# A change to a kernel

A Trainium2 kernel in Tile. Each change is traced through the code before it is run; then its result is given, and at the end why.

## The inputs

From the reference program:

~~~python
D_MODEL = 1024
BATCH = 1
SEQ = 1024
DEPTH = 1
CHUNK = 64
PLE_DIM = 256
ROPE_THETA = 10000.0
NORM_EPS = 1e-6
GLA_HEADS = 4
GLA_WIDTH = D_MODEL // 2
GLA_DK = GLA_WIDTH // 2 // GLA_HEADS
GLA_DV = GLA_WIDTH // GLA_HEADS
GLA_GATE_RANK = 16
GLA_GATE_NORM = 16.0
DIFF_HEADS = 4
DIFF_WIDTH = D_MODEL - GLA_WIDTH
DIFF_DV = DIFF_WIDTH // DIFF_HEADS
DIFF_DQK = DIFF_DV // 2
Q_BLOCK = 128
D_FF = 256 * ((8 * D_MODEL // 3 + 255) // 256)
CONV_W = 3
IN_SIZES = (GLA_HEADS * GLA_DK, GLA_HEADS * GLA_DK, GLA_WIDTH, GLA_WIDTH, GLA_GATE_RANK,
            DIFF_WIDTH, DIFF_WIDTH, DIFF_WIDTH)
IN_COLS = sum(IN_SIZES)
kernel_name = "hymba_gla_diffattn_convffn_ple"
_first_inputs = setup_inputs
_narrow_inputs = setup_inputs
~~~

The reference program's inputs, by name, type and shape:

~~~text
x: float32 [1, 1024, 1024]
p: float32 [1, 1, 1024, 256]
positions: int32 [1, 1024]
norm_mix: float32 [1, 1024]
w_in: float32 [1, 1024, 3088]
w_a_up: float32 [1, 16, 256]
b_a: float32 [1, 256]
gla_norm: float32 [1, 512]
lam_q1: float32 [1, 64]
lam_k1: float32 [1, 64]
lam_q2: float32 [1, 64]
lam_k2: float32 [1, 64]
diff_norm: float32 [1, 512]
w_out: float32 [1, 1024, 1024]
norm_ffn: float32 [1, 1024]
w_up: float32 [1, 1024, 5632]
conv_w: float32 [1, 3, 5632]
conv_b: float32 [1, 5632]
w_down: float32 [1, 2816, 1024]
norm_ple: float32 [1, 1024]
w_ple_gate: float32 [1, 1024, 1024]
w_ple_proj: float32 [1, 256, 1024]
norm_final: float32 [1024]
~~~

## The kernel

This version passes the check below. Parts that the changes do not touch are left out, as marked.

~~~python
import heapq
from contextlib import ExitStack
import concourse.bass as bass
import concourse.tile as tile
from concourse import mybir
from concourse.masks import make_identity
from concourse._compat import with_exitstack
F32 = mybir.dt.float32
F32R = mybir.dt.float32r
I32 = mybir.dt.int32
BF16 = mybir.dt.bfloat16
AF = mybir.ActivationFunctionType
ALU = mybir.AluOpType
AX = mybir.AxisListType
PSUM = bass.MemoryType.PSUM
P = 128
# ... lines 17 to 23 stand in the diff
GLO = (0, 1)
M03 = 2
LATE = 1
EARLY = 5
PSC = 4
LASTQ = 6
WOD = 16.0
WOS = 2
SQA = 0
FILL_END = 4
ROWS = 6
PRI = [1, 2, 1, 4, 3, 2, 1, 1]
DEL = [1.5, 5.0, 4.0, 2.6]
LOW = ['wo2', 'pp', 'wpp']
T = 1024
D = 1024
KB = D // P
HALF = 512
# ... lines 42 to 44 left out
DFF = 2816
NJ = DFF // P
# ... lines 47 to 60 left out
class Line:
    def __init__(self):
        self.now, self.n = 0.0, 0
        self.free = {"A": 0.0, "V": 0.0, "G": 0.0}
        self.todo = {"A": [], "V": [], "G": []}
        self.done, self.held, self.alias = {}, {}, {}
    def op(self, eng, cols, fn, prio=2, after=(), delay=0.0, key=None):
        self.n += 1
        key = key or self.n
        o = [eng, 0.07 + cols * {"A": 0.00087, "V": 0.00104, "G": 0.0023}[eng], fn, prio, list(after), self.now + delay, key]
        self.place(o)
        return key
# ... lines 73 to 96 left out
    def mark(self, key, t):
        self.done[key] = t
        for o in self.held.pop(key, []):
            self.place(o)
    def step(self, cost):
        self.now += cost
        while self.next(self.now):
            pass
    def need(self, *keys):
        for key in keys:
            while key not in self.done:
                if not self.next(1e9):
                    raise ValueError(key)
            self.now = max(self.now, self.done[key] + 0.1)
@with_exitstack
def kernel_body(ctx: ExitStack, tc: tile.TileContext, a, out, dbg=None):
    nc = tc.nc
    act, dve, pool, pe, sp = nc.scalar, nc.vector, nc.gpsimd, nc.tensor, nc.sync
    def mm(o, l, r, start, stop):
        return pe.matmul(o, l, r, start=start, stop=stop)
    def mm3(o, lh, ll, rh, rl, start, stop):
        mm(o, lh, rh, start, False)
        mm(o, lh, rl, False, False)
        mm(o, ll, rh, False, stop)
    def split(raw, hi, lo, lo_eng=None):
        act.copy(hi, raw)
        (lo_eng or dve).tensor_sub(lo, raw, hi.bitcast(F32))
    cst = ctx.enter_context(tc.tile_pool(name="cst", bufs=1))
    dram = ctx.enter_context(tc.tile_pool(name="dram", bufs=1, space=bass.MemoryType.DRAM))
    wp = ctx.enter_context(tc.tile_pool(name="wp", bufs=2))
    xu = ctx.enter_context(tc.tile_pool(name="xu", bufs=16))
    sm = ctx.enter_context(tc.tile_pool(name="sm", bufs=3))
    def ctile(shape, dt=F32, name="c"):
        wcnt[0] += 1
        return wp.tile(shape, dt, name=f"{name}{wcnt[0]}", tag="c", bufs=2)
# ... lines 132 to 134 left out
    ones_d = ones_r.bitcast(F32)
# ... lines 136 to 151 left out
    def after(ins):
# ... lines 153 to 157 left out
    wcnt = [0]
    def xt(shape, dt=F32R):
        wcnt[0] += 1
        return xu.tile(shape, dt, name=f"xt{wcnt[0]}", tag="xu")
    def raw_tile(src, shape):
        t = wp.tile(shape, F32, name=f"raw{wcnt[0]}", tag="raw")
# ... lines 164 to 166 left out
    def load_w(src, shape, lo_eng=None, new=None):
        raw = raw_tile(src, shape)
        n = wcnt[0]
        if new is None:
            hi = wp.tile(shape, F32R, name=f"wh{n}", tag="w", bufs=8)
            lo = wp.tile(shape, F32R, name=f"wl{n}", tag="w", bufs=8)
        else:
            hi, lo = new(0), new(1)
# ... lines 175 to 180 left out
    pp_d = dram.tile([2, 4, P, 2, HALF], F32, name="pp_d")
# ... lines 182 to 184 left out
    with ExitStack() as ph:
        r1 = ph.enter_context(tc.tile_pool(name="r1", bufs=1, side="right"))
        pd = ph.enter_context(tc.tile_pool(name="pd", bufs=2, space=PSUM))
        pm = ph.enter_context(tc.tile_pool(name="pm", bufs=1, space=PSUM))
        pn = ph.enter_context(tc.tile_pool(name="pn", bufs=1, space=PSUM))
        rstd = cst.tile([P, T], F32, name="rstd")
# ... lines 191 to 213 left out
        with tc.tile_pool(name="st", bufs=1, side="right") as st:
# ... lines 215 to 228 left out
            for h in range(2):
                acc = st.tile([P, HALF], F32, name="acc", bufs=2)
                g_ps = [pb.tile([P, HALF], F32, name=f"gps{i}", tag="gv") for i in range(4)]
                for kp in range(4):
                    raw = st.tile([P, 2, HALF], F32, name="xraw", bufs=4)
                    if h == 0 and kp < FIRST:
                        wraw = wp.tile([P, 2, HALF], F32, name=f"wraw{kp}", tag="raw")
                        wcnt[0] += 1
                        hi, lo = (wp.tile([P, 2, HALF], F32R, name=f"{n}{wcnt[0]}", tag="w", bufs=8) for n in ("wh", "wl"))
# ... lines 238 to 261 left out
                    sq = st.tile([P, 2, HALF], F32, name="sq", bufs=2)
# ... lines 263 to 268 left out
                    if kp == 3:
                        ms = pm.tile([P, HALF], F32, name=f"ms{h}", tag="m")
# ... lines 271 to 327 left out
        with ExitStack() as gs:
# ... lines 329 to 365 left out
            S = [None, None]
# ... lines 367 to 409 left out
            def mix(h, hp, qf, qb, kf, kbt, kdT, dec):
# ... lines 411 to 415 left out
                    at = g.tile([P, 2, P], F32, name="at", bufs=2)
# ... lines 417 to 450 left out
                for e in range(2):
                    hd = 2 * hp + e
                    last = e == 1
                    sq = g.tile([P, HALF], F32, name="sb" if last else "gsq")
# ... lines 455 to 458 left out
                    ms = pm.tile([P, HALF], F32, name="gms", tag="m")
# ... lines 460 to 504 left out
        def yt(shape, dt=F32R):
            wcnt[0] += 1
            return yu.tile(shape, dt, name=f"yt{wcnt[0]}", tag="yu")
# ... lines 508 to 532 left out
        for hd in range(4):
            wg = load_fm(4 + hd)
            z = yt([P, T], F32)
            for h in range(2):
                cs = slice(h * HALF, (h + 1) * HALF)
                ps = fm(*wg, h)
                dve.tensor_mul(z[:, cs], ps, rstd[:, cs])
            with after(last_exp):
                last_silu = act.activation(z, z, AF.Silu)
            on = yt([P, T], F32)
            sp.dma_start(on, on_d[hd])
            dve.tensor_mul(on, on, z)
            if hd % 2 == 0:
                ogp = [[yt([P, 2, HALF]) for i in range(2)] for h in range(2)]
            for h in range(2):
                split(on[:, h * HALF:(h + 1) * HALF], ogp[h][0][:, hd % 2], ogp[h][1][:, hd % 2])
            og.append([[ogp[h][i][:, hd % 2] for i in range(2)] for h in range(2)])
        load_v(0)
        with after(last_silu):
            tab2 = act.preload_act_table_set(LN_EXP)
    pd = ctx.enter_context(tc.tile_pool(name="pd2", bufs=2, space=PSUM, reuse_waits="tile"))
    pt = ctx.enter_context(tc.tile_pool(name="pt", bufs=1, space=PSUM, reuse_waits="tile"))
    hs, U = [[], []], {}
    def hblk(h, fb):
        return hs[h][fb // 2][:, fb % 2]
    sqs = {}
    def proj2(h, sq_tile):
        hs_ = slice(h * HALF, (h + 1) * HALF)
        for q in range(4):
            hs[h].append((xt if h else yt)([P, 2, HALF], F32))
            sp.dma_start(hs[h][q], h1_d[h, q])
        for fb in range(KB):
            q, b = divmod(fb, 2)
            fs = slice(fb * P, (fb + 1) * P)
            if fb > 1:
                line.need(("h", h, fb - 2))
            ps = pd.tile([P, HALF], F32, name="psw2", tag="d")
            for k in range(4):
                mm3(ps, wo2[k][0][:, fs], wo2[k][1][:, fs], od[k][0][:, hs_], od[k][1][:, hs_], k == 0, k == 3)
                line.step(0.68)
                if k < 3:
                    yield
            def add(fb=fb, q=q, b=b, ps=ps):
                dve.tensor_add(hblk(h, fb), hblk(h, fb), ps)
                if b:
                    sp.dma_start(h2_d[h, q], hs[h][q])
# ... lines 579 to 585 stand in the diff
                if not (h and q == 3):
                    k_ = line.op("G", HALF, lambda q=q: pool.tensor_add(sqs[h, q][:, 0], sqs[h, q][:, 0], sqs[h, q][:, 1]),
                                 1, (k_,), key=("sq", h, 0) if q == 0 else None)
                    if q:
                        line.op("G", HALF, lambda q=q: pool.tensor_add(sqs[h, q][:, 0], sqs[h, q][:, 0], sqs[h, q - 1][:, 0]),
                                1, (k_, ("sq", h, q - 1)), key=("sq", h, q))
            yield
    def rooted(key, ms, rs, new):
        tmp = []
        def sqr():
            tmp.append(new())
            act.activation(tmp[0], rs, AF.Square)
        k_ = None
        for e, fn in (
                ("A", lambda: act.activation(rs, ms, AF.Ln, bias=epsc)),
                ("A", lambda: act.activation(rs, rs, AF.Exp, scale=-0.5)),
                ("A", sqr),
                ("V", lambda: dve.scalar_tensor_tensor(out=tmp[0], in0=ms, scalar=EPS, in1=tmp[0],
                                                       op0=ALU.add, op1=ALU.mult)),
                ("V", lambda: dve.scalar_tensor_tensor(out=rs, in0=tmp[0], scalar=3.0, in1=rs,
# ... lines 606 to 611 stand in the diff
    sched.enter_context(tc.manual_schedule(engines={pe.engine, act.engine, dve.engine}))
    with ExitStack() as ph:
        ap_ = ph.enter_context(tc.tile_pool(name="at1", bufs=1, side="right", reuse_waits="tile"))
        aq = ph.enter_context(tc.tile_pool(name="at2", bufs=1, side="right", reuse_waits="tile"))
        pS = ph.enter_context(tc.tile_pool(name="pS", bufs=2, space=PSUM, reuse_waits="tile"))
        po = ph.enter_context(tc.tile_pool(name="po2", bufs=1, space=PSUM, reuse_waits="tile"))
        nrow = ap_.tile([1, 2, 64], BF16, name="nrow")
# ... lines 619 to 628 stand in the diff
                sp.dma_start(raw, src)
            else:
                raw = raw_tile(src, shape)
            two = [lambda t: t[:, 0:HALF], lambda t: t[:, HALF:T]] if len(shape) == 2 else [lambda t: t[:, 0], lambda t: t[:, 1]]
            hl = []
            def do(f):
                if not hl:
                    hl.extend((new(shape), new(shape)))
                    store(*hl)
                act.copy(f(hl[0]), f(raw))
            for i, f in enumerate(two):
                mid = line.op("A", HALF, lambda f=f: do(f), prio, (wait,) if wait else (), delay + 0.5 * i)
                le, lo_ = ("G", pool) if key[0] in LOW else ("V", dve)
                line.op(le, HALF, lambda f=f: lo_.tensor_sub(f(hl[1]), f(raw), f(hl[0]).bitcast(F32)), prio, (mid,),
                        key=key if i else None)
        def diff_v_end(tb, ps):
# ... lines 645 to 652 left out
            def rest(i):
                nonlocal t
                if i == 0:
                    t = wp.tile([P, 2, HALF], F32R, name="dvt", tag="raw")
# ... lines 657 to 660 left out
                sp.dma_start(dv_d[i, tb, :, P:], t.bitcast(F32)[:, i, P:])
            a_ = line.op("A", P, lambda: first(0), 1)
            line.op("V", P, lambda: first(1), 1, (a_,), key=("v", tb))
            a_ = line.op("A", 384, lambda: rest(0), PRI[7] if tb > 5 else 1, delay=0.0 if tb < 6 else DEL[2])
            line.op("V", 384, lambda: rest(1), PRI[7] if tb > 5 else 1, (a_,), key=("e", tb))
        def score(w, hd, j, i, mp):
            qb = 2 * j + i
            W = (qb + 1) * P
            if mp == 0:
                w.append([sm.tile([P, 2], F32, name="ssum"), None])
# ... lines 671 to 695 left out
            k_ = line.op("V", W, lambda: dve.tensor_reduce(out=nb, in_=s[:, 0:W], op=ALU.max, axis=AX.X, negate=True), 2)
# ... lines 697 to 721 left out
            line.op("V", wid, lambda: dve.tensor_sub(tl[:, 0:wid], tp[:, 0:wid], th[:, 0:wid].bitcast(F32)), 0, (k_,),
                    key=("t", hd, j, kp))
# ... lines 724 to 740 left out
        def squares(hd, j, o):
            sq = ap_.tile([P, 256], F32, name="asq", tag="aon", bufs=4)
            osb = ap_.tile([P, 256], F32, name="osb", tag="aon", bufs=4)
            k_ = line.op("V", 256, lambda: dve.tensor_copy(osb, o), PRI[0], key=("o", hd, j))
# ... lines 745 to 763 left out
                    ("V", lambda: dve.scalar_tensor_tensor(out=sq, in0=ms, scalar=mlim, in1=sq,
                                                           op0=ALU.is_lt, op1=ALU.mult)),
                    ("A", lambda: act.activation(on, sq, AF.Square)),
                    ("V", lambda: dve.scalar_tensor_tensor(out=on, in0=ms, scalar=leps, in1=on,
                                                           op0=ALU.add, op1=ALU.mult)),
                    ("V", lambda: dve.scalar_tensor_tensor(out=sq, in0=on, scalar=3.0, in1=sq,
                                                           op0=ALU.subtract, op1=ALU.mult)),
# ... lines 771 to 773 left out
            line.op("V", 256, lambda: dve.tensor_sub(ol[:, oc], osb, oh[:, oc].bitcast(F32)), 3, (k_,), key=("n", hd, j))
            issued.add((hd, j))
        def load_part(h):
            load_split(a["w_ple_proj"][h], [P, 2, HALF], yt, DEL[0], lambda hi, lo: wpp.update({h: (hi, lo)}),
                       ("wpp", h), PRI[2], yt)
            load_split(a["pT"][h], [P, 2, HALF], yt, DEL[1], lambda hi, lo: pp.update({h: (hi, lo)}), ("pp", h), PRI[2],
                       wait=("wpp", h))
        def beside():
            wo = {}
            for tbs in ((0,), (1,), (2,), (3,), (4,), (5,), (6, 7)):
                line.need(*[("e", tb - 2) for tb in tbs if tb > 1])
                ps = [pd.tile([P, HALF], F32, name="pst", tag="d") for tb in tbs]
                for kb in range(KB):
                    for t_, tb in zip(ps, tbs):
                        tm(t_, dvw, tb, (kb,))
                        line.step(0.64)
                        if (tb, kb % 2) == (7, 1):
                            line.mark(("dvw", kb // 2), line.now)
# ... lines 792 to 794 left out
                        if tbs[0] == 6 and tb == 6 and kb % 2 == 0:
                            k = kb // 2
                            load_split(a["w_out"][k * P:(k + 1) * P, :], [P, D], wt, DEL[3],
                                       lambda hi, lo, k=k: wo.update({k: (hi, lo)}), ("wo", k), PRI[3], wait=("dvw", k))
                        if (kb, tb) != (KB - 1, tbs[-1]):
                            yield
                for t_, tb in zip(ps, tbs):
                    diff_v_end(tb, t_)
                yield
            line.need(*[("wo", k) for k in range(4)])
            for h in range(2):
                r = raw_tile(a["xT"][h, 0], [P, 2, HALF])
                for q in range(4):
                    for b in range(2):
                        fs = slice((2 * q + b) * P, (2 * q + b + 1) * P)
                        ps = pd.tile([P, HALF], F32, name="psw", tag="d")
                        for k in range(4):
                            mm3(ps, wo[k][0][:, fs], wo[k][1][:, fs], og[k][h][0], og[k][h][1], k == 0, k == 3)
                            line.step(0.64)
                            if k < 3:
                                yield
                        def add(h=h, q=q, b=b, ps=ps, r=r):
                            dve.tensor_add(r[:, b], r[:, b], ps)
                            if b:
                                sp.dma_start(h1_d[h, q], r)
                        line.op("V", 512, add, PRI[5], key=("w", h, q, b))
                        if b == 0 and q < 3:
                            if h and q == 0:
                                line.need(("pp", 0))
                            rn = raw_tile(a["xT"][h, q + 1], [P, 2, HALF])
                        yield
# ... lines 826 to 850 stand in the diff
            for _ in proj2(0, lambda q: aq.tile([P, 2, HALF], F32, name="sq3", tag=("p1024", "p1")[q % 2])):
                yield
        issued = set()
        more = beside()
        steps = [(hd, j) for hd in range(4) for j in range(4)]
        ws = [[] for _ in steps]
        def work(n, ahead):
            items = []
            if ahead < len(steps):
                hd, j = steps[ahead]
                for i in range(2):
                    for mp in range(2):
                        items.append(((2 * j + i + 1) * 0.107, lambda i=i, mp=mp: score(ws[ahead], hd, j, i, mp)))
# ... lines 864 to 870 left out
        def run(items):
            for _, f in items:
                f()
        def shares(items, weights):
            tot, acc, c, k = sum(x[0] for x in items), 0.0, 0.0, 0
            for wt in weights:
                acc += wt
                out_ = []
                while k < len(items) and (c + 0.5 * items[k][0] <= tot * acc / sum(weights) or acc >= sum(weights) - 1e-6):
                    c += items[k][0]
                    out_.append(items[k])
                    k += 1
                yield out_
# ... lines 884 to 888 left out
        run(work(FILL[0], 0))
        run(work(FILL[1], 1))
        last = None
        for n, (hd, j) in enumerate(steps):
# ... lines 893 to 901 left out
            if n == 12:
                for k in range(4):
                    load_split(a["w_out"][(4 + k) * P:(5 + k) * P, :], [P, D], wt, WOD + WOS * k,
                               lambda hi, lo, k=k: wo2.update({k: (hi, lo)}), ("wo2", k), 5, yt)
            parts = shares(work(FILL[n + 2], n + 2), SHARE + [1.5] * j)
# ... lines 907 to 925 left out
        for _ in more:
            pass
        line.need(("sq", 0, 3))
    ph = ctx.enter_context(ExitStack())
    fp = ph.enter_context(tc.tile_pool(name="fp", bufs=1, side="right", reuse_waits="tile"))
    cwt = fp.tile([P, 2 * NJ, 4], F32, name="cwt")
    sp.dma_start(cwt, a["conv"])
    dve.tensor_scalar(out=gfin, in0=gfin, scalar1=-0.5, scalar2=None, op0=ALU.mult)
    pu = tc.alloc_tile_pool(name="pu", bufs=5, space=PSUM, reuse_waits="tile")
    NP = 2
    def stile(shape=(P, T), dt=F32):
        wcnt[0] += 1
        return fp.tile(list(shape), dt, name=f"s{wcnt[0]}", tag="s", bufs=4)
# ... lines 939 to 947 stand in the diff
        def hi():
            hl.extend((new([P, 2, HALF]), new([P, 2, HALF])))
            act.copy(hl[0], src())
        k_ = line.op("A", T, hi, prio, after)
        line.op("V", T, lambda: dve.tensor_sub(hl[1], src(), hl[0].bitcast(F32)), prio, (k_,), key=(name, q))
    def scaled(h, q):
        k_ = None
        for b in range(2):
            fb = 2 * q + b
            k_ = line.op("V", HALF, lambda fb=fb: dve.scalar_tensor_tensor(
                out=hblk(h, fb), in0=hblk(h, fb), scalar=gffn[:, fb:fb + 1], in1=rstd[:, h * HALF:(h + 1) * HALF],
                op0=ALU.mult, op1=ALU.mult), 1, (("r", h),) + ((k_,) if k_ else ()), key=("x", h, q) if b else None)
    def sums():
        b11, b21, b12, b22 = hs[0][0:2], hs[0][2:4], hs[1][0:2], hs[1][2:4]
        t1 = {}
        for q in range(2):
            scaled(1, q)
            def sub(q=q):
                t1[q] = xt([P, 2, HALF], F32)
                dve.tensor_sub(t1[q], b12[q], b11[q])
            line.op("V", T, sub, 1, (("x", 1, q),), key=("t1", q))
            operand("T1", q, lambda q=q: t1[q], xt, (("t1", q),))
        for q in range(2):
            scaled(1, 2 + q)
            operand("B22", q, lambda q=q: b22[q], xt, (("x", 1, 2 + q),), 2)
        for q in range(2):
            line.op("V", T, lambda q=q: dve.tensor_sub(b12[q], b22[q], b12[q]), 3, (("t1", q), ("x", 1, 2 + q)), key=("t3", q))
            operand("T3", q, lambda q=q: b12[q], xt, (("t3", q), ("T1", 0), ("T1", 1)), 3)
        for q in range(2):
            line.op("V", T, lambda q=q: dve.tensor_add(b11[q], b12[q], b11[q]), 4, (("t3", q), ("B11", q)), key=("t2", q))
            operand("T2", q, lambda q=q: b11[q], xt, (("t2", q), *[(n, i) for n in ("B22", "T3") for i in range(2)]), 4)
        for q in range(2):
            line.op("V", T, lambda q=q: dve.tensor_sub(b21[q], b21[q], b11[q]), 5, (("t2", q), ("B21", q)), key=("t4", q))
# ... lines 981 to 1026 stand in the diff
    def bank(key):
        if len(last_read) >= 5:
            line.need(last_read[-5])
        last_read.append(key)
        return pu.tile([P, HALF], F32, name="psu", tag="u")
    def product(n, name, ps, more=False):
        w, c, u = PRODUCTS[name]
        line.need(("w", w, n))
        wh, wl = W[n][w]
        for kb in range(4):
            line.need((u, kb // 2))
            uh, ul = U[u][kb // 2]
            for l, r, i in ((wh, uh, 0), (wh, ul, 1), (wl, uh, 2)):
                pe.matmul(ps, l[:, c + kb], r[:, kb % 2], start=(kb, i) == (0, 0) and not more, stop=(kb, i) == (3, 2),
                          skip_group_check=more)
            line.step(0.68)
        line.mark((name, n), line.now)
    S = {}
    def first_tile(n):
        S[n, 0] = stile()
    def evict1(n, x):
        def copy():
            first_tile(n)
            act.copy(S[n, 0][:, HALF:T], x)
        line.op("A", HALF, copy, 0, ((("cv", n - 2),) if n > 1 else ()) + ((("cg", n - 2),) if n > 1 else ()), key=("s1", n))
    def evict_c11(n, x):
        line.op("A", HALF, lambda: act.copy(S[n, 0][:, 0:HALF], x), 0, (("s1", n),), key=("C11", n))
    def add_to(n, i, lo, ps, key, after, src=None):
        def fn():
            if (n, i) not in S:
                S[n, i] = stile()
            o = S[n, i][:, lo:lo + HALF]
            j, l = src or (i, lo)
            dve.tensor_add(o, S[n, j][:, l:l + HALF], ps)
        line.op("V", HALF, fn, 0, after, key=key)
    def conv(n):
        c_ = {}
        def taps(i, name, after):
            blk = n + i * NJ
            def first():
                c_[i] = ctile([P, T])
                act.activation(c_[i], S[n, i], AF.Identity, scale=cwt[:, blk, 2:3], bias=cwt[:, blk, 3:4])
            k_ = line.op("A", T, first, 1, after + ((("mul", n - 1),) if n else ()))
            for d in (1, 2):
                k_ = line.op("V", T * 1.05, lambda d=d: dve.scalar_tensor_tensor(
                    out=c_[i][:, d:T], in0=S[n, i][:, 0:T - d], scalar=cwt[:, blk, 2 - d:3 - d], in1=c_[i][:, d:T],
                    op0=ALU.mult, op1=ALU.add), 2, (k_,), key=(name, n) if d == 2 else None)
        taps(1, "cv", (("C21", n), ("C22", n)))
        taps(0, "cg", (("C11", n), ("C12", n)))
        k_ = line.op("A", T, lambda: act.activation(c_[0], c_[0], AF.Gelu_apprx_tanh), 1, (("cg", n),))
        def mul():
# ... lines 1078 to 1094 stand in the diff
        def c22():
            o = S[n, 1][:, HALF:T]
# ... lines 1097 to 1102 stand in the diff
        add_to(n, 0, HALF, z, ("C12", n), (("C21", n),))
        conv(n)
    def pair(n, then=None):
        y = bank(("U2", n))
        product(n, "P6", y)
        if then:
            then(0)
        x = bank(("C11", n))
        product(n, "P1", x)
        evict1(n, x)
        add_to(n, 0, HALF, y, ("U2", n), (("s1", n),))
        w = bank(("C21", n))
        product(n, "P7", w)
        add_to(n, 1, HALF, w, ("U3", n), (("U2", n),), (0, HALF))
        z = bank(("C12", n))
        product(n, "P5", z)
        add_to(n, 1, HALF, z, ("C22", n), (("U3", n),))
        line.need(("s1", n))
        product(n, "P2", x, True)
        evict_c11(n, x)
        line.need(("U3", n))
        if then:
            then(1)
        product(n, "P4", w, True)
        add_to(n, 1, 0, w, ("C21", n), (("U2", n),), (0, HALF))
        line.need(("C22", n))
        product(n, "P3", z, True)
        add_to(n, 0, HALF, z, ("C12", n), (("C21", n),))
        conv(n)
    G = {}
    def load_j(j, new_g, new_w, raw_g, delay):
        rg = raw_g()
        sp.dma_start(rg, g_d[j])
        rw = raw_like((P, D))
        sp.dma_start(rw, a["w_down"][j * P:(j + 1) * P, :])
        for key, raw, new in (("dw", rw, new_w), ("dg", rg, new_g)):
            hl = []
            G[key, j] = hl
            def hi(hl=hl, raw=raw, new=new):
                hl.extend((new([P, T], F32R), new([P, T], F32R)))
                act.copy(hl[0], raw)
            k_ = line.op("A", T, hi, 3, delay=delay)
            line.op("V", T, lambda hl=hl, raw=raw: dve.tensor_sub(hl[1], raw, hl[0].bitcast(F32)), 3, (k_,), key=(key, j))
    def down_mm(ps, j, h, fb, start, stop):
        line.need(("dg", j), ("dw", j))
        (gh, gl), (dh, dl) = G["dg", j], G["dw", j]
        hs_, fs = slice(h * HALF, (h + 1) * HALF), slice(fb * P, (fb + 1) * P)
        mm3(ps, dh[:, fs], dl[:, fs], gh[:, hs_], gl[:, hs_], start, stop)
        line.step(0.68)
    nb = [0]
    def down_add(h, fb, ps, key):
        line.op("V", HALF, lambda: dve.tensor_add(hblk(h, fb), hblk(h, fb), ps), 0, key=key)
    def down_group(js, first=False, then=None):
        jobs = [(h, fb) for h in range(2) for fb in range(KB)]
        if first:
            group, jobs = jobs[:5], jobs[5:]
            ps = {}
            for x in group:
                nb[0] += 1
                ps[x] = bank(("down", nb[0]))
            for j in js:
                for x in group:
                    down_mm(ps[x], j, *x, j == js[0], j == js[-1])
            for i, x in enumerate(group):
                down_add(*x, ps[x], ("down", nb[0] - 4 + i))
        for i, (h, fb) in enumerate(jobs):
            nb[0] += 1
            ps = bank(("down", nb[0]))
            for j in js:
                down_mm(ps, j, h, fb, j == js[0], j == js[-1])
# ... lines 1173 to 1183 stand in the diff
            line.step(0.86)
# ... lines 1185 to 1227 stand in the diff
            if i == 0 and n + 1 < NJ:
                raws_up(n + 1)
                prep_cd(n + 1, 3, delay=4.0)
                prep_a(n + 1, 3, delay=8.0)
# ... lines 1232 to 1241 stand in the diff
        js.append(list(range(j0, j0 + c)))
        j0 += c
# ... lines 1244 to 1259 stand in the diff
            sp.dma_start(hs[h][q], h2_d[h, q])
    sgen = lambda: stile()
    down_group(js[0], True, lambda: load_group(1, sgen, 8.0))
    down_group(js[1], then=lambda: load_group(2, sgen, 6.0))
    down_group(js[2], then=lambda: load_group(3, sgen, 8.0))
    down_group(js[3], then=lambda: (load_group(4, sgen, 6.0), load_group(5, sgen, 6.0)))
    line.step(1000)
    prev, gts = ([(*G["dg", j], *G["dw", j]) for j in js[i]] for i in (4, 5))
    pu.release()
    pg = ph.enter_context(tc.tile_pool(name="pg", bufs=5, space=PSUM, reuse_waits="tile"))
    tab3 = act.preload_act_table_set(LN_EXP)
    line = Line()
    raws = {}
    def fetch(fb):
        raws[fb] = raw_tile(a["w_gate"][fb], [P, KB, P])
    def gate_split(fb, delay=0.0):
        lo_eng = "G" if fb in GLO else "V"
        def do():
            if fb in (2, 3):
                hl = [dtile((P, KB, P), F32R) for _ in range(2)]
            elif fb in (4, 5):
                hl = [xt([P, KB, P]) for i in range(2)]
            else:
                wcnt[0] += 1
                hl = [wp.tile([P, KB, P], F32R, name=f"wg{wcnt[0]}_{i}", tag="w", bufs=8) for i in range(2)]
            wg[fb] = hl
            act.copy(hl[0], raws[fb])
        k_ = line.op("A", T, do, 3, delay=delay)
# ... lines 1288 to 1290 left out
    def down_block(h, fb, gs, then=None):
        hs_ = slice(h * HALF, (h + 1) * HALF)
        fs = slice(fb * P, (fb + 1) * P)
# ... lines 1294 to 1297 left out
        ps = pg.tile([P, HALF], F32, name="psg", tag="g") if early else pd.tile([P, HALF], F32, name="psf", tag="d")
        for i, (gh, gl, dh, dl) in enumerate(gs):
            mm3(ps, dh[:, fs], dl[:, fs], gh[:, hs_], gl[:, hs_], i == 0, i == NP - 1)
        line.step(1.293)
        k_ = line.op("V", HALF, lambda: dve.tensor_add(hblk(h, fb), hblk(h, fb), ps), 0, key=("d", nd[0]))
# ... lines 1303 to 1305 left out
    def last_down(h, fb):
        def then(k_):
            if fb % 2 == 0:
                vv[h].append(tuple((xt if h else yt)([P, 2, HALF]) for _ in range(2)))
            hi, lo = (x[:, fb % 2] for x in vv[h][-1])
            k1 = line.op("A", HALF, lambda: act.activation(hi, hblk(h, fb), AF.Copy, scale=gple[:, fb:fb + 1]), 1, (k_,))
            line.op("V", HALF, lambda: dve.scalar_tensor_tensor(
                out=lo, in0=hblk(h, fb), scalar=gple[:, fb:fb + 1], in1=hi.bitcast(F32), op0=ALU.mult,
                op1=ALU.subtract), 1, (k1,), key=("v", h, fb))
            if fb % 2:
                q = fb // 2
                st = norm.setdefault(h, {})
                def square():
                    st[q] = stile((P, 2, HALF))
                    act.activation(st[q], hs[h][q], AF.Square)
                k1 = line.op("A", T, square, 2, (k_,) + ((("sq", h, q - 1),) if q > 1 else ()))
                k1 = line.op("G", HALF, lambda: pool.tensor_add(st[q][:, 0], st[q][:, 0], st[q][:, 1]), 1, (k1,),
                             key=("sq", h, q) if q == 0 else None)
                if q:
                    line.op("G", HALF, lambda: pool.tensor_add(st[q][:, 0], st[q][:, 0], st[q - 1][:, 0]), 1,
                            (k1, ("sq", h, q - 1)), key=("sq", h, q))
        down_block(h, fb, gts, then)
    def mean(h):
        line.need(("sq", h, 3))
        st = norm[h]
        st["ms"] = pt.tile([P, HALF], F32, name="ms3", tag="t")
# ... lines 1332 to 1344 left out
        k_ = line.op("A", W, ln, 0)
        k_ = line.op("A", W, ex, 0, (k_,))
        k_ = line.op("A", W, sqr, 0, (k_,))
        k_ = line.op("V", W, lambda: dve.scalar_tensor_tensor(out=tmp[0], in0=ms, scalar=EPS, in1=tmp[0],
                                                              op0=ALU.add, op1=ALU.mult), 0, (k_,))
        line.op("V", W, lambda: dve.scalar_tensor_tensor(out=rs, in0=tmp[0], scalar=3.0, in1=rs,
                                                         op0=ALU.subtract, op1=ALU.mult), 0, (k_,), key=key)
    ng, free = [0], []
    def gate(h, c0, c1, fb, st):
        W = c1 - c0
# ... lines 1355 to 1370 left out
        W = c1 - c0
# ... lines 1372 to 1390 left out
        k_ = line.op("V", W, scale, 1, [("r", h, 0)] + free[-2:-1], key=gkey)
        k_ = line.op("A", W, tanh, 1, (k_, st["root"]))
        k_ = line.op("V", W, lambda: dve.scalar_tensor_tensor(out=sg[0], in0=sg[0], scalar=1.0, in1=pr,
                                                              op0=ALU.add, op1=ALU.mult), 1, (k_,))
        k_ = line.op("V", W, lambda: dve.scalar_tensor_tensor(out=o, in0=sg[0], scalar=0.5, in1=o,
                                                              op0=ALU.mult, op1=ALU.add), 1, (k_,))
        free.append(k_ if fb == 0 else ("a", h, c0, fb))
        k_ = line.op("V" if fb == KB - 1 else "A", W, square, 1, (k_,), key=("q", h, c0, fb))
        if fb and not (end and fb >= LASTQ):
            e = "V" if end or fb > 5 else "G"
            line.op(e, W, lambda: (dve if e == "V" else pool).tensor_add(st["acc"], st["acc"], sg[0]),
                    2, (k_, ("q", h, c0, fb - 1) if fb == 1 else ("a", h, c0, fb - 1)), key=("a", h, c0, fb))
        if end and fb >= LASTQ:
            st["last", fb] = sg
    def mean2(h, c0, c1, st):
        st["ms"] = pt.tile([P, HALF], F32, name="ms4", tag="t")[:, 0:c1 - c0]
# ... lines 1407 to 1417 left out
        W = c1 - c0
# ... lines 1419 to 1425 left out
        for fb in range(KB):
# ... lines 1427 to 1443 left out
    with tc.manual_schedule(engines={pool.engine}):
# ... lines 1445 to 1448 left out
        for fb in range(KB):
# ... lines 1450 to 1452 left out
        for fb in range(KB):
# ... lines 1454 to 1459 left out
        part = PARTS[0]
        st = {}
        ready = []
        for fb in range(KB):
# ... lines 1464 to 1482 left out
        for fb in range(4, KB):
            x = gate(*part, fb, st)
            added(*part, fb, st, *x)
        for part_n in PARTS[1:]:
# ... lines 1487 to 1494 left out
            part, st = part_n, sn
# ... lines 1496 to 1506 left out
def layout(i):
# ... lines 1508 to 1519 left out
    for pr in range(2):
        for base in (1552, 2064):
            for xx in range(2):
                cols = np.concatenate([base + 64 * (4 * pr + j) + 32 * xx + ar(32) for j in range(4)])
# ... lines 1524 to 1526 left out
    conv = np.concatenate([np.asarray(i["conv_w"])[0], np.asarray(i["conv_b"])], axis=0)
# ... lines 1528 to 1561 left out
~~~

## The check

Each version is built for the chip and then run in the instruction-level simulator with its race detector on. The run must end, and the outputs must be finite and agree with the reference within bounds. A version can fail by a data race, a semaphore race, a deadlock, NaN or inf, wrong values, a read of memory that it has not written, or a refusal by the build. The simulator fills memory that was never written with NaN and refuses most reads of bytes that still belong to an earlier tile. Tile gives a tile its slot at its first write; tiles of one tag take their slots in the order in which the code first writes them, while other ready work may be reordered; a deadlock over slots is found when the kernel is built.

## Change 1, to the kernel above

~~~diff
--- before.py
+++ after.py
@@ -17,7 +17,7 @@
 WARM = 9
 FIRST = 1
 GAK = 0
-FILL = [10, 8, 6, 15, 12, 13, 6, 10, 12, 9, 7, 10, 10, 6, 7, 9, 11, 8]
+FILL = [10, 8, 6, 15, 12, 13, 6, 9, 10, 8, 6, 9, 9, 7, 5, 6, 5, 8]
 SHARE = [1.19, 3.5999999999999996]
 CV = 4
 PARTS = ((0, 0, 512), (1, 0, 256), (1, 256, 512))
@@ -579,7 +579,7 @@
             def square(q=q):
                 sqs[h, q] = sq_tile(q)
                 act.activation(sqs[h, q], hs[h][q], AF.Square)
-            k_ = line.op("V", HALF, add, 1, key=("h", h, fb))
+            k_ = line.op("V", HALF, add, 0, key=("h", h, fb))
             if b:
                 k_ = line.op("A", T, square, 1, (k_,) + ((("sq", h, q - 1),) if q > 1 else ()),
                              key=("sq", h, 3) if h and q == 3 else None)
@@ -606,6 +606,72 @@
                                                        op0=ALU.subtract, op1=ALU.mult))):
             k_ = line.op(e, HALF, fn, 0, (k_,) if k_ else ())
         line.op("V", 0, lambda: None, 0, (k_,), key=key)
+    pp, wpp = {}, {}
+    def embedding(c, new, cost):
+        for h in range(2):
+            line.need(("pp", h), ("wpp", c))
+            for q in (2 * c, 2 * c + 1):
+                r = new([P, 2, HALF])
+                for b in range(2):
+                    fs = slice((2 * (q % 2) + b) * P, (2 * (q % 2) + b + 1) * P)
+                    ps = pd.tile([P, HALF], F32, name="psp", tag="d")
+                    for k in range(2):
+                        mm3(ps, wpp[c][0][:, k, fs], wpp[c][1][:, k, fs], pp[h][0][:, k], pp[h][1][:, k],
+                            k == 0, k == 1)
+                        line.step(cost)
+                        if k < 1:
+                            yield
+                    def copy(h=h, q=q, b=b, ps=ps, r=r):
+                        act.copy(r[:, b], ps)
+                        if b:
+                            sp.dma_start(pp_d[h, q], r)
+                    line.op("A", HALF, copy, PRI[6], key=("y", h, q, b))
+                    yield
+        line.mark(("emb", c), line.now)
+    def wt(shape, dt=F32R):
+        wcnt[0] += 1
+        return wp.tile(shape, dt, name=f"wt{wcnt[0]}", tag="w", bufs=8)
+    W = {}
+    def raws_up(n, new=None, which=(0, 1)):
+        for i in which:
+            t = (new or dtile)((P, KB, P))
+            sp.dma_start(t, a["w_up"][n + i * NJ])
+            W.setdefault(n, {})["raw", i] = t
+    def parted(n, name, src, shape, new, prio, after, delay):
+        cols = shape[1] * shape[2]
+        hl = []
+        W[n][name] = hl
+        def hi():
+            hl.extend(new())
+            act.copy(hl[0], src())
+        k_ = line.op("A", cols, hi, prio, after, delay)
+        line.op("V", cols, lambda: dve.tensor_sub(hl[1], src(), hl[0].bitcast(F32)), prio, (k_,), key=("w", name, n))
+    def prep_a(n, prio=3, delay=0.0, new=None):
+        parted(n, "a", lambda: W[n]["raw", 0], (P, KB, P), new or (lambda: (yt([P, KB, P]), yt([P, KB, P]))), prio, (), delay)
+    def prep_b(n, prio=3, after=(), delay=0.0):
+        def new():
+            t = dtile((P, 2, 4, P), F32R)
+            return t[:, 0], t[:, 1]
+        parted(n, "b", lambda: W[n]["raw", 1][:, 4:8], (P, 4, P), new, prio, after, delay)
+    def prep_cd(n, prio=3, after=(), delay=0.0, new=None):
+        new = new or raw_like
+        rg, rv = W[n]["raw", 0], W[n]["raw", 1]
+        s_ = {}
+        def s1():
+            s_["c"] = new((P, KB, P))
+            dve.tensor_add(s_["c"][:, 0:4], rv[:, 0:4], rv[:, 4:8])
+        k_ = line.op("V", HALF, s1, prio, after, delay)
+        k_ = k2 = line.op("V", HALF, lambda: dve.tensor_sub(s_["c"][:, 4:8], s_["c"][:, 0:4], rg[:, 0:4]), prio, (k_,), delay)
+        parted(n, "c", lambda: s_["c"], (P, KB, P), lambda: (wt([P, KB, P]), wt([P, KB, P])), prio, (k_,), delay)
+        def s3():
+            s_["d"] = new((P, KB, P))
+            dve.tensor_sub(s_["d"][:, 0:4], rg[:, 0:4], rv[:, 0:4])
+        k_ = line.op("V", HALF, s3, prio, (k2,), delay)
+        k_ = line.op("V", HALF, lambda: dve.tensor_sub(s_["d"][:, 4:8], rg[:, 4:8], s_["c"][:, 4:8]), prio, (k_,), delay)
+        parted(n, "d", lambda: s_["d"], (P, KB, P), lambda: (wt([P, KB, P]), wt([P, KB, P])), prio, (k_,), delay)
+    def raw_like(shape):
+        wcnt[0] += 1
+        return wp.tile(list(shape), F32, name=f"raw{wcnt[0]}", tag="raw")
     wo2 = {}
     dvw = [load_w(a["wtm"][1, i], [P, 2, HALF]) for i in range(4)]
     sched = ctx.enter_context(ExitStack())
@@ -619,10 +685,6 @@
         pool.memset(nrow[:, 0], 1.0)
         pool.memset(nrow[:, 1], NEG)
         line = Line()
-        pp, wpp = {}, {}
-        def wt(shape):
-            wcnt[0] += 1
-            return wp.tile(shape, F32R, name=f"wt{wcnt[0]}", tag="w", bufs=8)
         def load_split(src, shape, new, delay, store, key, prio=4, via=None, wait=None):
             if via:
                 raw = via(shape, F32)
@@ -826,25 +888,10 @@
                     r = rn
                 line.need(("w", h, 3, 1))
                 load_part(h)
-            for h, c in ((0, 0), (1, 0), (0, 1), (1, 1)):
-                line.need(("pp", h), ("wpp", c))
-                for q in (2 * c, 2 * c + 1):
-                    r = wp.tile([P, 2, HALF], F32, name="ppo", tag="raw")
-                    for b in range(2):
-                        fs = slice((2 * (q % 2) + b) * P, (2 * (q % 2) + b + 1) * P)
-                        ps = pd.tile([P, HALF], F32, name="psp", tag="d")
-                        for k in range(2):
-                            mm3(ps, wpp[c][0][:, k, fs], wpp[c][1][:, k, fs], pp[h][0][:, k], pp[h][1][:, k],
-                                k == 0, k == 1)
-                            line.step(0.64)
-                            if k < 1:
-                                yield
-                        def copy(h=h, q=q, b=b, ps=ps, r=r):
-                            act.copy(r[:, b], ps)
-                            if b:
-                                sp.dma_start(pp_d[h, q], r)
-                        line.op("A", 512, copy, PRI[6], key=("y", h, q, b))
-                        yield
+            for _ in embedding(0, raw_like, 0.64):
+                yield
+            raws_up(0, raw_like)
+            prep_a(0, 4, 6.0)
             while (3, 1) not in issued:
                 yield
             line.need(*[("n", k, i) for i in range(2) for k in range(4)], *[("wo2", k) for k in range(4)])
@@ -939,9 +986,6 @@
     def dtile(shape=(P, T), dt=F32):
         wcnt[0] += 1
         return fp.tile(list(shape), dt, name=f"d{wcnt[0]}", tag="d", bufs=4)
-    def wt(shape, dt=F32R):
-        wcnt[0] += 1
-        return wp.tile(shape, dt, name=f"wt{wcnt[0]}", tag="w", bufs=8)
     def operand(name, q, src, new, after, prio=1):
         hl = []
         U.setdefault(name, {})[q] = hl
@@ -981,46 +1025,6 @@
         done4 = [(n, i) for n in ("t4", "T2") for i in range(2)]
         for q in range(2):
             operand("T4", q, lambda q=q: b21[q], yt, (*done4, *((("T4", 0), ("P2", 0)) if q else ())), 5)
-    W = {}
-    def raws_up(n, which=(0, 1)):
-        for i in which:
-            t = dtile((P, KB, P))
-            sp.dma_start(t, a["w_up"][n + i * NJ])
-            W.setdefault(n, {})["raw", i] = t
-    def parted(n, name, src, shape, new, prio, after, delay):
-        cols = shape[1] * shape[2]
-        hl = []
-        W[n][name] = hl
-        def hi():
-            hl.extend(new())
-            act.copy(hl[0], src())
-        k_ = line.op("A", cols, hi, prio, after, delay)
-        line.op("V", cols, lambda: dve.tensor_sub(hl[1], src(), hl[0].bitcast(F32)), prio, (k_,), key=("w", name, n))
-    def prep_a(n, prio=3, delay=0.0):
-        parted(n, "a", lambda: W[n]["raw", 0], (P, KB, P), lambda: (yt([P, KB, P]), yt([P, KB, P])), prio, (), delay)
-    def prep_b(n, prio=3, after=(), delay=0.0):
-        def new():
-            t = dtile((P, 2, 4, P), F32R)
-            return t[:, 0], t[:, 1]
-        parted(n, "b", lambda: W[n]["raw", 1][:, 4:8], (P, 4, P), new, prio, after, delay)
-    def prep_cd(n, prio=3, after=(), delay=0.0):
-        rg, rv = W[n]["raw", 0], W[n]["raw", 1]
-        s_ = {}
-        def s1():
-            s_["c"] = raw_like((P, KB, P))
-            dve.tensor_add(s_["c"][:, 0:4], rv[:, 0:4], rv[:, 4:8])
-        k_ = line.op("V", HALF, s1, prio, after, delay)
-        k_ = k2 = line.op("V", HALF, lambda: dve.tensor_sub(s_["c"][:, 4:8], s_["c"][:, 0:4], rg[:, 0:4]), prio, (k_,), delay)
-        parted(n, "c", lambda: s_["c"], (P, KB, P), lambda: (wt([P, KB, P]), wt([P, KB, P])), prio, (k_,), delay)
-        def s3():
-            s_["d"] = raw_like((P, KB, P))
-            dve.tensor_sub(s_["d"][:, 0:4], rg[:, 0:4], rv[:, 0:4])
-        k_ = line.op("V", HALF, s3, prio, (k2,), delay)
-        k_ = line.op("V", HALF, lambda: dve.tensor_sub(s_["d"][:, 4:8], rg[:, 4:8], s_["c"][:, 4:8]), prio, (k_,), delay)
-        parted(n, "d", lambda: s_["d"], (P, KB, P), lambda: (wt([P, KB, P]), wt([P, KB, P])), prio, (k_,), delay)
-    def raw_like(shape):
-        wcnt[0] += 1
-        return wp.tile(list(shape), F32, name=f"raw{wcnt[0]}", tag="raw")
     PRODUCTS = {"P1": ("a", 0, "B11"), "P2": ("a", 4, "B21"), "P3": ("d", 4, "B22"), "P4": ("b", 0, "T4"),
                 "P5": ("c", 0, "T1"), "P6": ("c", 4, "T2"), "P7": ("d", 0, "T3")}
     last_read = []
@@ -1078,17 +1082,52 @@
             dve.tensor_mul(c_[0], c_[0], c_[1])
             sp.dma_start(g_d[n], c_[0])
         line.op("V", T, mul, 2, (k_, ("cv", n)), key=("mul", n))
-    def pair_first(n):
+    def first_pairs():
+        ns, z, w, y = (0, 1), {}, {}, {}
+        for n in ns:
+            z[n] = bank(("C12", n))
+            product(n, "P5", z[n])
+            def keep(n=n):
+                S[n, 1] = stile()
+                act.copy(S[n, 1][:, HALF:T], z[n])
+            line.op("A", HALF, keep, 0, key=("s5", n))
+        for n in ns:
+            line.need(("s5", n))
+            product(n, "P3", z[n], True)
+        for n in ns:
+            w[n] = bank(("C21", n))
+            product(n, "P7", w[n])
+        for n in ns:
+            y[n] = pd.tile([P, HALF], F32, name="psu", tag="d")
+            product(n, "P6", y[n])
+            add_to(n, 0, HALF, y[n], ("U2", n), (("s1", n),))
+            def c22(n=n):
+                o = S[n, 1][:, HALF:T]
+                dve.tensor_add(o, o, S[n, 0][:, HALF:T])
+            line.op("V", HALF, c22, 0, (("U2", n), ("s5", n)), key=("c22", n))
+            add_to(n, 1, HALF, w[n], ("C22", n), (("c22", n),))
+        for n in ns:
+            line.need(("C22", n))
+            product(n, "P4", w[n], True)
+            add_to(n, 1, 0, w[n], ("C21", n), (("U2", n),), (0, HALF))
+            add_to(n, 0, HALF, z[n], ("C12", n), (("C21", n),))
+            conv(n)
+    def last_pair(n, then):
         z = bank(("C12", n))
         product(n, "P5", z)
         def keep():
             S[n, 1] = stile()
             act.copy(S[n, 1][:, HALF:T], z)
-        line.op("A", HALF, keep, 0, key=("s5", n))
+        line.op("A", HALF, keep, 0, (("cv", n - 2), ("cg", n - 2)), key=("s5", n))
+        then(0)
         w = bank(("C21", n))
         product(n, "P7", w)
         line.need(("s5", n))
         product(n, "P3", z, True)
+        then(1)
+        x = bank(("C11", n))
+        product(n, "P1", x)
+        evict1(n, x)
         y = bank(("U2", n))
         product(n, "P6", y)
         add_to(n, 0, HALF, y, ("U2", n), (("s1", n),))
@@ -1097,6 +1136,9 @@
             dve.tensor_add(o, o, S[n, 0][:, HALF:T])
         line.op("V", HALF, c22, 0, (("U2", n), ("s5", n)), key=("c22", n))
         add_to(n, 1, HALF, w, ("C22", n), (("c22", n),))
+        then(2)
+        product(n, "P2", x, True)
+        evict_c11(n, x)
         line.need(("C22", n))
         product(n, "P4", w, True)
         add_to(n, 1, 0, w, ("C21", n), (("U2", n),), (0, HALF))
@@ -1173,11 +1215,9 @@
             down_add(h, fb, ps, ("down", nb[0]))
             if then and i == 0:
                 then()
-    raws_up(0)
-    prep_a(0, 3, 4.0)
-    prep_b(0, 3, (), 5.0)
+    prep_cd(0, 5, new=dtile)
     for n, _ in enumerate(proj2(1, lambda q: stile((P, 2, HALF)))):
-        if n == 8:
+        if n == 3:
             line.need(("sq", 0, 3))
             ms = pt.tile([P, HALF], F32, name="ms3", tag="t")
             mm(ms, ones_d, sqs[0, 3][:, 0], True, True)
@@ -1185,43 +1225,40 @@
             rooted(("r", 0), ms, rstd[:, 0:HALF], lambda: stile()[:, 0:HALF])
             for q in range(4):
                 scaled(0, q)
-                operand(("B11", "B21")[q // 2], q % 2, lambda q=q: hs[0][q], yt, (("x", 0, q),), 2)
-        if n == 12:
-            raws_up(1, (0,))
-            prep_a(1, 3, 4.0)
-    x = [None, None]
-    x[0] = bank(("C11", 0))
-    product(0, "P1", x[0])
-    evict1(0, x[0])
-    line.need(("sq", 1, 2))
-    ms = pt.tile([P, HALF], F32, name="ms3", tag="t")
-    mm(ms, ones_d, sqs[1, 2][:, 0], True, False)
-    line.need(("sq", 1, 3))
-    for b in range(2):
-        mm(ms, ones_d, sqs[1, 3][:, b], False, b == 1)
-    line.step(2.6)
-    rooted(("r", 1), ms, rstd[:, HALF:T], lambda: stile()[:, 0:HALF])
-    sums()
-    prep_cd(0, 2)
-    line.need(("s1", 0))
-    product(0, "P2", x[0], True)
-    evict_c11(0, x[0])
-    x[1] = bank(("C11", 1))
-    product(1, "P1", x[1])
-    evict1(1, x[1])
-    line.need(("s1", 1))
-    product(1, "P2", x[1], True)
-    evict_c11(1, x[1])
-    line.need(("w", "d", 0))
-    raws_up(1, (1,))
+                operand(("B11", "B21")[q // 2], q % 2, lambda q=q: hs[0][q], yt,
+                        (("x", 0, q), *((("emb", 1),) if q > 1 else ())), 2)
+        if n == 20:
+            line.need(("w", "d", 0))
+            raws_up(1)
+            prep_a(1, 4, 4.0, lambda: (dtile((P, KB, P), F32R), dtile((P, KB, P), F32R)))
+    x = []
+    for n in range(2):
+        x.append(bank(("C11", n)))
+        product(n, "P1", x[n])
+        evict1(n, x[n])
+        if n == 0:
+            line.need(("sq", 1, 2))
+            ms = pt.tile([P, HALF], F32, name="ms3", tag="t")
+            mm(ms, ones_d, sqs[1, 2][:, 0], True, False)
+            line.need(("sq", 1, 3))
+            for b in range(2):
+                mm(ms, ones_d, sqs[1, 3][:, b], False, b == 1)
+            line.step(2.6)
+            rooted(("r", 1), ms, rstd[:, HALF:T], lambda: stile()[:, 0:HALF])
+            sums()
     prep_cd(1, 6, (), 4.0)
-    pair_first(0)
-    prep_b(1, 4)
-    line.need(("w", "d", 1))
+    for _ in embedding(1, ctile, 0.68):
+        pass
+    for n in range(2):
+        line.need(("s1", n))
+        product(n, "P2", x[n], True)
+        evict_c11(n, x[n])
+    prep_b(0, 6)
+    prep_b(1, 6)
     raws_up(2)
     for f in (prep_cd, prep_a):
-        f(2, 3, delay=6.0)
-    pair_first(1)
+        f(2, 7, delay=6.0)
+    first_pairs()
     prep_b(2, 3)
     def ahead(n):
         def then(i):
@@ -1232,10 +1269,9 @@
             elif i == 1:
                 pass
         return then
-    for n in range(2, NJ):
+    for n in range(2, NJ - 1):
         pair(n, ahead(n))
-        if n + 1 < NJ:
-            prep_b(n + 1, 1)
+        prep_b(n + 1, 1)
     groups = [(6, 0), (3, 1), (6, 0), (3, 1), (2, 2), (2, 3)]
     js, j0 = [], 0
     for c, _ in groups:
@@ -1244,16 +1280,17 @@
     low = lambda shape: xt(shape)
     def low_w(k):
         return wt if k < 4 else xt
-    def load_group(i, raw_g, gap):
+    def load_group(i, raw_g, gap, part=slice(None)):
         kind = groups[i][1]
-        for k, j in enumerate(js[i]):
+        for k, j in list(enumerate(js[i]))[part]:
             if kind == 0:
                 load_j(j, xt, low_w(k), raw_g, gap * k)
             elif kind == 1:
                 load_j(j, yt, yt if k == 0 else dtile, raw_g, gap * k)
             else:
                 load_j(j, xt, xt if kind == 2 else wt, raw_g, gap * k)
-    load_group(0, dtile, 5.0)
+    last_pair(NJ - 1, lambda i: load_group(0, dtile, 0.0, slice(i - 1, i)) if i else None)
+    load_group(0, dtile, 3.0, slice(2, None))
     for h in range(2):
         hs[h] = [yt([P, 2, HALF], F32) for _ in range(4)]
         for q in range(4):
~~~

### Trace

**1. The diff, hunk by hunk.**
- `FILL` has smaller shares for later attention steps. `add` in `proj2` goes from priority 1 to 0.
- `embedding`, `wt`, `W`, `raws_up`, `parted`, `prep_*` and `raw_like` move up to the kernel's scope. `embedding` works on half `c`, writes `pd` tag "d", copies on ScalarE, stores `pp_d` and marks `("emb", c)`.
- `beside` runs `embedding(0, raw_like, 0.64)`, then `raws_up(0, raw_like)` (tag "raw") and `prep_a(0, 4, 6.0)` (tag "yu").
- `pair_first` becomes `first_pairs` (tags "u", "s", and "d" of `pd`). `last_pair` is new.
- Before `proj2(1)`: `prep_cd(0, 5, new=dtile)`. At n == 20: `raws_up(1)` and `prep_a(1)` into `dtile`. B21's operands wait for `("emb", 1)`.
- After the P1 products: `prep_cd(1, 6, (), 4.0)`, `embedding(1, ctile, 0.68)`, the P2 products, `prep_b(0, 6)`, `prep_b(1, 6)`, `raws_up(2)`, preparations for 2, `first_pairs()`.
- The pair loop stops at `NJ - 1`; `load_group` takes a `part`.

**2. Are the moved names bound when they are used?**
`raws_up` uses `(new or dtile)`. Its first call passes `raw_like`, and `dtile` is defined before `raws_up(1)`. `wt(shape, dt=F32R)` accepts the one-argument call `new(shape)` in `load_split`. `line` is a variable of `tile_hymba_kernel`, assigned before the generator `embedding` runs. Every name is bound.

**3. `embedding`: are loops and stores complete?**
With c = 0, q is 0 and 1 for h = 0, 1; with c = 1, q is 2 and 3. All eight `pp_d[h, q]` are stored. `wpp[c]` is read under key c, and `load_part(h)` writes `wpp` at h = 0 and 1. For c = 1 four [P, 2, HALF] F32 tiles of 4 KiB pass through tag "c" with two slots. Each leaves after its own DMA, before `conv` needs the tag. If a ScalarE copy is traced late, the PE waits for a `pd` slot; the copy itself waits for matmuls already issued and, where it first writes `r`, for a slot that an earlier tile leaves after its DMA. No cycle appears here.

**4. `first_pairs`: PSUM and arithmetic.**
The banks are asked for in the order C11 0, C11 1, C12 0, C12 1, C21 0, C21 1. The sixth request does `line.need(last_read[-5])`, which is ("C11", 0), already evicted. y[0] and y[1] take the two `pd` slots, so five plus two suffice. z holds P5; `keep` copies it and `need(("s5", n))` precedes P3. w holds P7 for C22, and P4 is added only after `need(("C22", n))`. The accumulating products use start=False in a bank whose first matmul had start=True, with no second start between; by the Trainium skill's PSUM page they add where the written bits are set. The sums give the same three quarters, C12, C21 and C22, as the removed `pair_first`.

**5. Tag "raw": who holds the two slots?**
`wp` has `bufs=2` and `raw_like` gives no count of its own, so "raw" has two slots. `raws_up(0, raw_like)` fills both, with raw(0,0) and raw(0,1).
- raw(0,0) is read by `prep_a(0)` and `prep_cd(0)`, so it can leave early.
- raw(0,1) is read by `prep_cd(0)` and also by `prep_b(0)`: `lambda: W[n]["raw", 1][:, 4:8]`, in the ScalarE copy and the VectorE subtraction.

`prep_b(0, 6)` now comes after `embedding(1)` and both P2 products. `prep_cd(1, 6, (), 4.0)` comes before it and takes its default `raw_like`. Its `s1` writes c(1), which can have raw(0,0)'s slot. Its `s3` writes d(1), a second "raw" tile. c(1) is still live then, because the next op reads it: `s_["d"][:, 4:8], rg[:, 4:8], s_["c"][:, 4:8]`. So d(1) must have raw(0,1)'s slot, and `s3` must wait for both ops of `prep_b(0)`.

**6. Can VectorE order put `s3` of 1 in front of b(0)'s subtraction?**
VectorE is under `manual_schedule` and the queue is in order. Both have priority 6. `prep_cd(1)` becomes eligible 4 µs after it is queued. `prep_b(0)` is queued about 16 × 0.68 + 2 × 2.72 = 16.3 µs later. If VectorE ever had a gap before that, `s3` would go first and block for ever on an op behind it. `sums` keeps VectorE busy at priorities 1 to 5, so this order is possible but not fixed; lines 73 to 96 of `Line` are left out. The other order has to be followed too.

**7. Tag "d" of `fp`: the other order.**
`dtile` has `bufs=4`. First writes in code order:
- c(0), d(0): released once w/c and w/d of 0 are made; `line.need(("w", "d", 0))` closes that at n == 20.
- raw(1,0), raw(1,1): slots 3 and 4.
- a(1) hi and lo: slots 1 and 2, held until P2 of 1 has read them.
- then `prep_b(0, 6)` and `prep_b(1, 6)` only enqueue their ops; `raws_up(2)` follows with no `step` or `need` between, and issues its `sp.dma_start` at once. raw(2,0) and raw(2,1) are therefore written before b(0).

raw(2,0) and raw(2,1) take the two slots of a(1). All four are now raw(1,0), raw(1,1), raw(2,0), raw(2,1). b(0) is a fifth tile: `t = dtile((P, 2, 4, P), F32R)`.

**8. Which of the four can leave before b(0)?**
- raw(1,1) is read by `prep_b(1)` and by `s3` of 1.
- raw(1,0) is read by `s3` of 1 and by the op after it.
- raw(2,0) is read by `s3` of 2, which needs a second "raw" slot just as `s3` of 1 does.
- raw(2,1) is read by `s3` of 2 and by `prep_b(2)`.

Each release needs an `s3` of 1 or 2. Each such `s3` needs raw(0,1)'s slot, and that needs b(0). b(0) needs one of the four. The cycle is closed: b(0) copy → "d" slot → `s3` → "raw" slot → b(0) copy.

**9. Does something removed formerly broke it?**
The earlier text kept `prep_cd(0)` and `prep_b(0)` ahead, and had `line.need(("w", "d", 1))` before `raws_up(2)`, so raw(1,0) was finished with before the new raws came. That wait is gone. The new `line.need(("w", "d", 0))` concerns pair 0 only. Could the missing body of `place` issue an op at once? `step` and `need` both call `next` to issue, and `op` only calls `place`, so the printed lines point to queueing. Should b(0) and b(1) be issued at once, they would take a(1)'s slots, and of this cycle only the order of step 6 would remain dangerous.

**10. Remaining places, briefly.**
`yt` holds hs[0] 4, wo2 8, pp 4, wpp 2, a(0) 2 and B11 4, 24 tiles in all, with B21 held back for `("emb", 1)`; the pool's count is not printed. `last_pair` loads j = 0, then 1, then the rest with `slice(2, None)`, so all six appear once.

**11. Weighing.**
Values and PSUM order look right. The slot cycle over tags "raw" and "d" of steps 5 to 8 does not depend on the schedule, provided queued ops wait for `step` or `need`. The forecast is a deadlock over slots, to be found when the kernel is built.

Verdict before the run: it deadlocks (chance of passing: 14 in 100).

### Result

The version deadlocked.

~~~text
DeadlockException: Deadlock detected!
Tile wt158_5060 (needed by I-5062, InstTensorCopy from kernel.py::646) is waiting for a slot of tag 'w' of pool 'wp' (bufs=8); all of that tag's slots are held by wt136_4677, wt137_4678, wt139_4767, wt140_4768, wt143_4794, wt144_4795, wt145_4799, wt146_4800.
Tile psw2_5116 (needed by I-5117, InstMatmult from kernel.py::116) is waiting for a slot of tag 'd' of pool 'pd2' (bufs=2); all of that tag's slots are held by psw2_5076, psw2_5095.
If the tiles on a line above must be live at the same time, raise bufs= for their tag or give some of them another tag.
  line 1595, in kernel: with tile.TileContext(nc) as tc:
~~~

## Trying a fix

`wt158` is the high half of a pair 0 split: line 646 is `act.copy(hl[0], src())` in `parted`, called by `prep_cd(0, 5, new=dtile)`. That `new` moves only the scratch; the halves still come from `wt`, tag w. Its eight slots are held by four hi/lo pairs, `wt136` to `wt146`, which fit `wo2`: four `load_split` calls pass `wt` as `new` and `yt` only as `via`. Step 10 misplaced them in `yt`. `proj2(1)` reads `wo2` until its last block. ScalarE and VectorE stop in order, the adds behind them never free `psw2_5076` and `psw2_5095`, and `psw2_5116` stops the PE. The change put this call before the loop, and the wait at n == 20 inside it. Both must follow the loop. The raw/d cycle of steps 5 to 8 is mended too, and pair 2 is guarded against priority 7 splits.

~~~diff
--- before.py
+++ after.py
@@ -1216,5 +1216,4 @@
             if then and i == 0:
                 then()
-    prep_cd(0, 5, new=dtile)
     for n, _ in enumerate(proj2(1, lambda q: stile((P, 2, HALF)))):
         if n == 3:
@@ -1228,8 +1227,5 @@
                 operand(("B11", "B21")[q // 2], q % 2, lambda q=q: hs[0][q], yt,
                         (("x", 0, q), *((("emb", 1),) if q > 1 else ())), 2)
-        if n == 20:
-            line.need(("w", "d", 0))
-            raws_up(1)
-            prep_a(1, 4, 4.0, lambda: (dtile((P, KB, P), F32R), dtile((P, KB, P), F32R)))
+    prep_cd(0, 5, new=dtile)
     x = []
     for n in range(2):
@@ -1247,5 +1243,8 @@
             rooted(("r", 1), ms, rstd[:, HALF:T], lambda: stile()[:, 0:HALF])
             sums()
-    prep_cd(1, 6, (), 4.0)
+            line.need(("w", "d", 0))
+            raws_up(1)
+            prep_a(1, 4, 4.0, lambda: (dtile((P, KB, P), F32R), dtile((P, KB, P), F32R)))
+    prep_cd(1, 6, (("w", "b", 0),), 4.0)
     for _ in embedding(1, ctile, 0.68):
         pass
@@ -1256,9 +1255,11 @@
     prep_b(0, 6)
     prep_b(1, 6)
+    line.need(("w", "b", 0), ("w", "b", 1), ("w", "d", 1))
     raws_up(2)
-    for f in (prep_cd, prep_a):
-        f(2, 7, delay=6.0)
+    prep_cd(2, 7, (("s5", 1),), 6.0)
+    prep_a(2, 7, 6.0)
     first_pairs()
     prep_b(2, 3)
+    line.need(("w", "a", 2), ("w", "b", 2), ("w", "d", 2))
     def ahead(n):
         def then(i):
~~~

After `proj2(1)` all eight w slots can go to c and d of pairs 0 and 1. b(0) and b(1) take the d slots of a(1) after P2, b(0) frees a raw slot for d(1), and only then come the raws of pair 2. No tile space is added. The remaining risks are the hidden count of `yt`, the unprinted parts of `Line`, and a fault later in the down products. A pass is somewhat more likely than not. Chance of passing: 66 in 100.

The patched version passed the check.

The run confirms that the slot deadlock is gone; the patched version was not run on a chip. The patch cures it but adds more order than needed: "Both must follow the loop" is false, because only the `wt` splits and the wait on them must come behind the adds that the last matmuls reading `wo2` need. It gives up the overlap of the `c` and `d` additions and the pair 1 raws with `proj2(1)`. "The raw/d cycle of steps 5 to 8 is mended too" is unproven, as is the guard for pair 2: no run tested either alone.

## Why change 1 failed

The rule comes from the check: a tile takes its slot at its first write, and the code's `bufs=8` makes a ninth `w` tile wait for a release. That release needs the last reader to get through, so no operation that this reader depends on may stand behind the waiting write on an in-order queue. The passing kernel queued `prep_cd(0, 2)` after `proj2(1)`, when every reader of `wo2` had already been issued.

On a chip. The build stops while the instructions are being ordered, so no program exists and nothing reaches a chip.

The trace in hindsight. The outcome was reached by a wrong cause: steps 5 to 8 built a cycle over `raw` and the tag "d" of `fp`, while the run stopped over `w` and `pd2`.

Step 10 is false where it says "`yt` holds hs[0] 4, wo2 8": the calls pass `wt`, so `wo2` fills `w`, and the step's own count of 24 falls to 16. Step 7 is false where it says that the wait "closes that at n == 20": the splits had no `w` slots then. Step 9 calls that wait new, but it was moved from after the P2 products.

Steps 6 and 9 leaned on left-out `Line` code. The cycle of step 8 was never reached by the failing run, and the patched version changed those lines together with the rest, so no run bears it out or refutes it.

To carry over. When a change queues work that writes new tiles earlier, list for each tag it writes which tiles hold the slots at that point, reading the allocator argument of every loader, and check that their last readers do not wait behind the new ops on an in-order queue.
